# A change to a kernel

A Trainium2 kernel in Tile. Each change is traced through the code before it is run; then its result is given, and at the end why.

## The inputs

From the reference program:

~~~python
D_MODEL = 1024
BATCH = 1
SEQ = 512
DEPTH = 2
DEC_BATCH = 8
DEC_SEQ = 1
PAST_LEN = 1024
PAGE_SIZE = 128
D_FF = 2816
CONV_CH = D_MODEL // 2
CONV_A_WIDTH = 31
LRU_CH = D_MODEL // 2
LRU_BLOCKS = 8
LRU_BLOCK = LRU_CH // LRU_BLOCKS
CONV_B_WIDTH = 4
LRU_C = 8.0
ATT_HEADS = 8
ATT_HD = 64
ATT_VD = 2 * ATT_HD
N_MEM = 256
XATT_HEADS = 4
XATT_HD = D_MODEL // XATT_HEADS
Q_BLOCK = 128
N_EVEN = (DEPTH + 1) // 2
N_ODD = DEPTH // 2
EPS = 1e-6
NEG_INF = -1e30
kernel_name = 'hybrid_conformer_rglru_diffattn_step'
~~~

The reference program's inputs, by name, type and shape:

~~~text
x_prompt: float32 [1, 512, 1024]
x_sample: float32 [8, 1, 1024]
state_conv_a: float32 [1, 8, 30, 512]
state_conv_b: float32 [1, 8, 3, 512]
state_lru: float32 [1, 8, 512]
cache_k: float32 [1, 80, 128, 8, 128]
cache_v: float32 [1, 80, 128, 8, 128]
cache_mem_k: float32 [2, 8, 256, 4, 256]
cache_mem_v: float32 [2, 8, 256, 4, 256]
page_table: int32 [8, 8]
mem_prompt: float32 [1, 256, 1024]
ffn1_g: float32 [2, 1024]
ffn1_w_in: float32 [2, 1024, 5632]
ffn1_w_out: float32 [2, 2816, 1024]
mix_g: float32 [2, 1024]
even_w_in: float32 [1, 1024, 2048]
conv_a_w: float32 [1, 31, 512]
conv_a_b: float32 [1, 512]
conv_a_ln_g: float32 [1, 512]
conv_a_ln_b: float32 [1, 512]
conv_b_w: float32 [1, 4, 512]
conv_b_b: float32 [1, 512]
lru_w_a: float32 [1, 8, 64, 64]
lru_b_a: float32 [1, 512]
lru_w_x: float32 [1, 8, 64, 64]
lru_b_x: float32 [1, 512]
lru_lambda: float32 [1, 512]
even_w_out: float32 [1, 1024, 1024]
attn_w_in: float32 [1, 1024, 3072]
lam_q1: float32 [1, 64]
lam_k1: float32 [1, 64]
lam_q2: float32 [1, 64]
lam_k2: float32 [1, 64]
attn_subln_g: float32 [1, 128]
attn_w_out: float32 [1, 1024, 1024]
xattn_g: float32 [2, 1024]
xattn_w_q: float32 [2, 1024, 1024]
xattn_w_kv: float32 [2, 1024, 2048]
xattn_w_out: float32 [2, 1024, 1024]
ffn2_g: float32 [2, 1024]
ffn2_w_in: float32 [2, 1024, 5632]
ffn2_w_out: float32 [2, 2816, 1024]
final_g: float32 [1024]
~~~

## The kernel

This version passes the check below. Parts that the changes do not touch are left out, as marked.

~~~python
import math
from contextlib import ExitStack
import concourse.bass as bass
import concourse.tile as tile
from concourse import mybir
from concourse.masks import make_identity
F32 = mybir.dt.float32
R32 = mybir.dt.float32r
BF16 = mybir.dt.bfloat16
I32 = mybir.dt.int32
AF = mybir.ActivationFunctionType
OP = mybir.AluOpType
AX = mybir.AxisListType
P = 128
D = 1024
KT = 8
T = 512
NS = 8
TT = T + NS
# ... lines 20 to 43 left out
def halves(ap, n):
    return ap.rearrange("p (s n) -> p s n", s=2, n=n)
class Weights:
# ... lines 47 to 53 left out
        t = self.raw_pool.tile([P, KT, P], F32, name="wraw", tag="wraw")
# ... lines 55 to 62 left out
        hi = self.split_pool.tile([P, KT, P], R32, name="whi", tag="whi")
# ... lines 64 to 71 left out
    def prime(self, ahead=None):
        self.load()
        while self.n_split < min(len(self.plan), self.at + 1 + (self.ahead_split if ahead is None else ahead)):
# ... lines 75 to 82 left out
class Background:
# ... lines 84 to 87 left out
    def step(self):
        self.busy = True
        c = None
        while self.gens and c is None:
# ... lines 92 to 97 left out
    def tick(self, us):
# ... lines 99 to 104 left out
        while self.budget > 0:
            c = self.step()
            if c is None:
# ... lines 108 to 110 left out
    def drain(self):
        while self.step() is not None:
            pass
class Filler:
# ... lines 115 to 118 left out
    def one(self):
        while self.gens:
            try:
                return next(self.gens[0])
            except StopIteration:
                self.gens.pop(0)
        return None
    def fill(self, us):
        self.credit += us
        while self.credit > 0:
            c = self.one()
            if c is None:
                self.credit = 0.0
                return
            self.credit -= c
    def until(self, cond):
        while not cond():
            assert self.one() is not None
    def all(self):
        while self.one() is not None:
            pass
def build(tc, a, outs):
    nc = tc.nc
    (o_yp, o_ys, o_pca, o_pcb, o_plru, o_pk, o_pv, o_pmk, o_pmv,
     o_sca, o_scb, o_slru, o_sk, o_sv) = outs
    ctx = ExitStack()
    V, S, G, PE = nc.vector, nc.scalar, nc.gpsimd, nc.tensor
    bg = Background()
    cst = ctx.enter_context(tc.tile_pool(name="cst", bufs=1))
    res = ctx.enter_context(tc.tile_pool(name="res", bufs=1))
# ... lines 149 to 159 stand in the diff
    def wsrc(w, r0, nk, c0):
        return w[r0:r0 + nk * P, c0:c0 + P].rearrange("(k p) c -> p k c", p=P)
    def unit(key, w, r0, nk, c0, whole=False):
        plan.append((key, wsrc(w, r0, nk, c0), nk, whole))
    CHUNKS = [(0, 8), (8, 8), (16, 6)]
    CHUNKS_LAST = [(16, 6), (0, 8), (8, 8)]
    PLAIN = {"f1_0": (0, 1, 2, 8, 16), "f2_0": (0, 1, 2, 8, 16), "f1_1": (0, 8, 16)}
    LAG = 2
    def plan_ffn(tag, win, wout, chunks=CHUNKS, plain=None):
        for f0, nf in chunks:
            for f in range(f0, f0 + nf):
                whole = plain is not None and f not in plain
                unit((tag, "g", f), win, 0, KT, f * P, whole)
                unit((tag, "u", f), win, 0, KT, FF + f * P, whole)
            for o in range(KT):
                unit((tag, "o", f0, o), wout, f0 * P, nf, o * P)
    def plan_sq(tag, w, n=KT, o0=0, whole=False):
        for o in range(o0, n):
            unit((tag, o), w, 0, KT, o * P, whole)
    plan_ffn("f1_0", a["ffn1_w_in"][0], a["ffn1_w_out"][0], plain=PLAIN["f1_0"])
    for i in range(4):
        unit(("z", i), a["even_w_in"][0], 0, KT, i * P)
        unit(("z", 4 + i), a["even_w_in"][0], 0, KT, (4 + i) * P)
    for i in range(8, 16):
        unit(("z", i), a["even_w_in"][0], 0, KT, i * P)
    plan_sq("kv0", a["xattn_w_kv"][0], 16, whole=True)
    plan_sq("mo0", a["even_w_out"][0], 2)
    plan_sq("kv1", a["xattn_w_kv"][1], KV1_EARLY, whole=True)
# ... lines 188 to 195 left out
    for h in range(KT):
        unit(("ak", h), a["attn_w_in"][0], 0, KT, D + h * P)
        unit(("av", h), a["attn_w_in"][0], 0, KT, 2 * D + h * P)
# ... lines 199 to 207 left out
    ones = cst.tile([P, P], F32, name="ones")
    V.memset(ones, 1.0)
    eps_t = cst.tile([P, 1], F32, name="eps_t")
    V.memset(eps_t, EPS)
# ... lines 212 to 226 left out
    lamT = prmB[:, 24:28]
    cbW = prmB[:, 28:44]
    sublnG = prmB[:, 44:45]
    class Norm:
        def __init__(self, which, l, hilo=True, seven=None):
            self.which, self.l, self.hilo, self.seven = which, l, hilo, seven
            self.act, self.done = [], set()
            self.ss = res.tile([P, TT], F32, name="ssum", tag="ssum", bufs=1)
            self._rstd = res.tile([P, TT], F32, name="rstd", tag="rstd", bufs=1)
        def tile_(self, k, c0=0, c1=TT):
            self.parts(k, c0, c1)
            self.square(k, c0, c1)
            if self.seven and k % 2:
                for _ in self.seven.operands(self, k // 2):
                    pass
        def parts(self, k, c0=0, c1=TT):
            x = xT[k][:, c0:c1]
            if self.hilo:
                if len(self.act) == k:
                    self.act.append((acts.tile([P, TT], R32, name="ah", tag="ah"),
                                     acts.tile([P, TT], R32, name="al", tag="al")))
                ah, al = self.act[k]
                g = gcol(self.which, self.l, k)
                S.activation(ah[:, c0:c1], x, AF.Copy, scale=g)
                V.scalar_tensor_tensor(al[:, c0:c1], x, g, f32(ah[:, c0:c1]), op0=OP.mult, op1=OP.subtract)
        def square(self, k, c0=0, c1=TT):
            x = xT[k][:, c0:c1]
            if k == 0:
# ... lines 255 to 261 stand in the diff
                todo = [r for r in ((0, T), (T, TT)) if r not in self.done and c0 <= r[0] and r[1] <= c1]
                if len(todo) == 2:
                    todo = [(0, TT)]
                for r in todo:
                    self._finish(*r)
                    self.done.add(r)
                self.done.add((c0, c1))
# ... lines 269 to 279 stand in the diff
        hi, lo = hl
        ah, al = act
        for m, (w, x) in enumerate(((hi, ah), (hi, al), (lo, ah))):
            for s in range(2):
                PE.matmul(p[:, s, :n], w[:, j, :], x[:, s * n:(s + 1) * n],
                          start=first and m == 0, stop=last and m == 2)
        us = 6 * n / 2340.0
        bg.tick(us)
        return us
    def mm3(p, hl, act, n, ks=None):
        ks = list(range(len(act)) if ks is None else ks)
        for j, k in enumerate(ks):
            mmq(p, hl, act[k], k, n, j == 0, j == len(ks) - 1)
    def mm3_gen(p, hl, act, n):
        for k in range(len(act)):
            yield mmq(p, hl, act[k], k, n, k == 0, k == len(act) - 1)
    def new_pair():
        return (acts.tile([P, TT], R32, name="ah", tag="ah"), acts.tile([P, TT], R32, name="al", tag="al"))
    def split(src, c0=0, c1=TT):
        hi, lo = new_pair()
        S.copy(hi[:, c0:c1], src[:, c0:c1])
        V.tensor_sub(lo[:, c0:c1], src[:, c0:c1], f32(hi[:, c0:c1]))
        return hi, lo
    split_act = []
    def split_psum(p, n):
        hi, lo = new_pair()
        split_act.append(S.copy(halves(hi[:, :2 * n], n), p[:, :, :n]))
        V.tensor_sub(halves(lo[:, :2 * n], n), p[:, :, :n], halves(f32(hi[:, :2 * n]), n))
        return hi, lo
    def scaled(p, rstd, name, out=None):
        n = rstd.shape[-1] // 2
        t = t2(name) if out is None else out
        V.tensor_mul(halves(t[:, :2 * n], n), p[:, :, :n], halves(rstd, n))
        return t
    class Seven:
# ... lines 315 to 317 left out
        def operands(self, nrm, j):
            e, o = xT[2 * j], xT[2 * j + 1]
            ge, go = (gcol(nrm.which, nrm.l, k) for k in (2 * j, 2 * j + 1))
            sc = self.pool.tile([P, 5, H2], F32, name="tsc", tag="tsc")
            xo = t2("xo")
            S.activation(sc[:, 0::4, :], e.rearrange("p (s n) -> p s n", s=2), AF.Copy, scale=ge)
            S.activation(xo, o, AF.Copy, scale=go)
            yield
            b22 = xo[:, H2:]
            V.tensor_sub(sc[:, 0, :], sc[:, 4, :], sc[:, 0, :])
            V.tensor_sub(sc[:, 1:3, :], sc[:, 0::4, :], b22[:, None, :].to_broadcast([P, 2, H2]))
            V.tensor_add(sc[:, 3, :], xo[:, :H2], sc[:, 1, :])
            yield
            hi = self.pool.tile([P, 4, H2], R32, name="th", tag=f"th{j}")
            lo = self.pool.tile([P, 4, H2], R32, name="tl", tag=f"tl{j}")
# ... lines 333 to 335 left out
        def prep(self, tag, f, out):
# ... lines 337 to 340 left out
            def pair(tag, pool, shape, bufs=None):
                kw = {} if bufs is None else {"bufs": bufs}
                return tuple(pool.tile(shape, R32, name=tag[0] + x, tag=tag[1] + x, **kw) for x in ("hi", "lo"))
            s12 = self.pool.tile([P, 2, 4, P], F32, name="sums", tag="sums", bufs=2)
            gh, gl = (wspl.tile([P, KT, P], R32, name=x, tag=x) for x in ("whi", "wlo"))
# ... lines 346 to 352 left out
            h12, l12 = pair("ss", self.pool, [P, 2, 4, P], 3)
# ... lines 354 to 356 left out
            V.tensor_add(s43[:, 0], a12, s12[:, 1])
            S.copy(h12[:, 1], s12[:, 1])
            yield
            V.tensor_sub(l12, s12, f32(h12))
            V.tensor_sub(s43[:, 1], a21, a11)
            h43, l43 = pair("ss", self.pool, [P, 2, 4, P], 3)
            S.copy(h43[:, 0], s43[:, 0])
            yield
            S.copy(h43[:, 1], s43[:, 1])
            yield
            V.tensor_sub(l43, s43, f32(h43))
            h22, l22 = pair("ww", self.pool, [P, 4, P], 2)
            S.copy(h22, a22)
            V.tensor_sub(l22, a22, f32(h22))
            out.update(a11=(gh[:, 0::2, :], gl[:, 0::2, :]), a12=(gh[:, 1::2, :], gl[:, 1::2, :]), a22=(h22, l22),
                       s1=(h12[:, 0], l12[:, 0]), s2=(h12[:, 1], l12[:, 1]),
                       s4=(h43[:, 0], l43[:, 0]), s3=(h43[:, 1], l43[:, 1]))
        def product(self, dst, w, ops, first):
            with (tc.issue_after(self.last) if self.last else ExitStack()):
                for j in range(4):
                    xh, xl = ops(j)
                    for m, (wt, x) in enumerate(((w[0], xh), (w[0], xl), (w[1], xh))):
                        e = PE.matmul(dst[:, :H2], wt[:, j, :], x, start=first and j == 0 and m == 0,
                                      stop=j == 3 and m == 2, skip_group_check=True)
            self.last = e.ins
            bg.tick(12 * H2 / 2340.0)
        def run(self, nrm, w, step, before):
            def b(k, s):
# ... lines 385 to 392 stand in the diff
            self.product(A, w["a11"], b(0, 0), True)
            S.copy(g[:, lower], A)
            before()
            step()
            self.product(B, w["s1"], t(0), True)
            S.copy(u[:, upper], B)
            step()
            self.product(C, w["a12"], b(1, 0), True)
            V.tensor_add(g[:, lower], g[:, lower], C)
            step()
            self.product(A, w["s2"], t(1), False)
            S.copy(g[:, upper], A)
            step()
            self.product(B, w["s4"], b(1, 1), False)
            V.tensor_add(g[:, upper], g[:, upper], B)
            V.tensor_mul(g, g, r)
            step()
            self.product(E, w["a22"], t(3), True)
            S.activation(g, g, AF.Silu)
            step()
            self.product(A, w["s3"], t(2), False)
            S.copy(u[:, lower], A)
            V.tensor_add(u[:, upper], u[:, upper], A)
            V.tensor_add(u[:, lower], u[:, lower], E)
            step()
            def rest():
                V.tensor_mul(u, g, u)
                return split(u)
            return rest
    def ffn7(tag, nrm, post, seven, chunks=CHUNKS, first=iter(())):
        plain = PLAIN[tag]
        for ci, (f0, nf) in enumerate(chunks):
            hs, after = [], []
            def rest():
                while after:
                    hs.append(after.pop(0)())
            def outs():
                ws.prime(0)
                for _ in range(6):
                    yield
                ws.prime(1)
            w = None
            for f in range(f0, f0 + nf):
                nxt, todo = {}, first
                def step():
                    next(todo, None)
                if f in plain:
# ... lines 440 to 454 stand in the diff
                        u = t2("u")
                        V.tensor_mul(halves(u, H2), halves(g, H2), pu[:, :, :H2])
                        return split(u)
                    after.append(last)
                else:
                    todo = seven.prep(tag, f + 1, nxt) if f + 1 < f0 + nf else outs()
                    after.append(seven.run(nrm, w, step, rest))
                if todo is not first:
                    for _ in todo:
                        pass
                w = nxt
            rest()
            r = nrm.rstd()
            for o in range(KT):
                p = ps()
                mm3(p, ws.next((tag, "o", f0, o)), hs, H2)
                t = scaled(p, r, "t")
                V.scalar_tensor_tensor(xT[o], t, 0.5, xT[o], op0=OP.mult, op1=OP.add)
                if ci == len(chunks) - 1:
                    post(o)
    def ffn(tag, nrm, post, chunks=CHUNKS, lag=None):
        act = nrm.act
        for ci, (f0, nf) in enumerate(chunks):
            cols = T if lag and ci < LAG else TT
            n = cols // 2
            if lag and ci == LAG:
                lag()
            hs = []
            for f in range(f0, f0 + nf):
                pg = ps()
                mm3(pg, ws.next((tag, "g", f)), act, n)
                pu = ps()
                mm3(pu, ws.next((tag, "u", f)), act, n)
                g = scaled(pg, nrm.rstd(0, cols), "g")
                S.activation(g[:, :cols], g[:, :cols], AF.Silu)
                u = scaled(pu, nrm.rstd(0, cols), "u")
# ... lines 491 to 493 left out
            for o in range(KT):
                p = ps()
                mm3(p, ws.next((tag, "o", f0, o)), hs, n)
                x = halves(xT[o][:, :cols], n)
# ... lines 498 to 500 left out
    def to_rows(srcs, dst):
        for c, s in enumerate(srcs):
            n = s.shape[-1]
            PE.transpose(dst[:n, c // 4, (c % 4) * P:(c % 4 + 1) * P], s, ident)
    def row_scale(nrm, out, mult):
        r = nrm.rstd(0, TT) if (0, TT) in nrm.done else nrm.rstd(0, T)
# ... lines 507 to 510 left out
    scrK = [drp.tile([D, 256], F32, name=f"scrK{l}") for l in range(2)]
    scrV = [drp.tile([256, D], F32, name=f"scrV{l}") for l in range(2)]
    scrM = drp.tile([D, 256], F32, name="scrM")
# ... lines 514 to 543 left out
    with ExitStack() as ctx1:
        sp = ctx1.enter_context(tc.tile_pool(name="start", bufs=1))
# ... lines 546 to 548 left out
        ctx2 = ExitStack()
        sp = ctx2.enter_context(tc.tile_pool(name="xin", bufs=1))
        rg = sp.tile([72, P], F32, name="rg")
        for n, (nm, r) in enumerate((("ffn1_g", 16), ("mix_g", 16), ("xattn_g", 16), ("ffn2_g", 16), ("final_g", 8))):
# ... lines 553 to 555 left out
        for tb in range(4):
            xi = sp.tile([P, D], F32, name=f"xin{tb}")
            nc.sync.dma_start(xi, a["x_prompt"][0, tb * P:(tb + 1) * P, :])
            xin.append(xi)
        xis = sp.tile([NS, D], F32, name="xis")
        S.dma_start(xis, a["x_sample"][:, 0, :])
        ws.load()
        pg = ps()
        PE.transpose(pg[:, 0, :72], rg, ident[:72, :72])
        for k in range(KT):
            PE.transpose(pg[:, 1, k * NS:(k + 1) * NS], xis[:, k * P:(k + 1) * P], ident[:NS, :NS])
        V.tensor_copy(gains, pg[:, 0, :72])
        for k in range(KT):
            S.copy(xT[k][:, T:], pg[:, 1, k * NS:(k + 1) * NS])
        n0 = Norm("ffn1", 0)
        px = [ps() for _ in range(4)]
# ... lines 572 to 574 left out
        ws.prime(0)
        for k in range(KT):
            e = (V.tensor_copy if k // 2 % 2 == 0 else S.copy)(xT[k][:, :T], px[k // 2][:, k % 2, :])
            n0.parts(k)
        with tc.issue_after(e.ins):
            ws.prime(1)
        for k in range(KT):
            n0.square(k)
        ctx2.close()
        r = 0
        for nm in ("conv_a_b", "conv_a_ln_g", "conv_a_ln_b", "conv_b_b", "lru_b_a", "lru_b_x", "lru_lambda"):
            G.dma_start(rb[r:r + 4], a[nm][0].rearrange("(r c) -> r c", c=P))
            r += 4
        G.dma_start(rb[28:44], a["conv_b_w"][0].rearrange("t (r c) -> (t r) c", c=P))
        G.dma_start(rb[44:45], a["attn_subln_g"])
        G.dma_start(rc, a["conv_a_w"][0].rearrange("t (r c) -> (t r) c", c=P))
        G.dma_start(rh, a["state_lru"][0].rearrange("b (r c) -> (b r) c", c=P))
        def start_params():
            yield 10.0
            pg = ps()
            PE.transpose(pg[:, 0, :45], rb, ident[:45, :45])
            PE.transpose(pg[:, 0, 64:188], rc, ident[:124, :124])
            PE.transpose(pg[:, 0, 192:224], rh, ident[:32, :32])
            V.tensor_copy(prmB, pg[:, 0, :45])
            V.tensor_copy(cw.rearrange("p t i -> p (t i)"), pg[:, 0, 64:188])
            V.tensor_copy(h0T.rearrange("p b i -> p (b i)"), pg[:, 0, 192:224])
            yield 0.1
        bg.rate = 0.3
# ... lines 603 to 610 stand in the diff
            return acts.tile([P, TT], F32, name="big" + tag, tag=tag)
        with tc.tile_pool(name="mix0", bufs=1) as mp:
            us = mp.tile([P, 4, NS, W_A], F32, name="us")
            rs = mp.tile([P, 4, NS, 4], F32, name="rs")
            ue = mp.tile([P, 4, 30 + T], F32, name="ue")
            re = mp.tile([P, 4, 3 + T], F32, name="re")
            mem = mp.tile([P, 2, D], F32, name="mem")
            S.dma_start(mem, a["mem_prompt"][0].rearrange("(t p) d -> p t d", p=P))
            hist = mp.tile([120, 2, 512], F32, name="hist", tag="stg")
            G.dma_start(hist, a["state_conv_a"][0].rearrange("(q b) t c -> (b t) q c", q=2))
            histb = mp.tile([24, 512], F32, name="histb", tag="stgb")
            G.dma_start(histb, a["state_conv_b"][0].rearrange("b t c -> (b t) c"))
            gws = []
            for nm in ("lru_w_a", "lru_w_x"):
                gw = mp.tile([P, 4, P], F32, name=nm, tag="gw")
                G.memset(gw, 0.0)
                for half in range(2):
                    src = a[nm][0].rearrange("(i s) p c -> s p i c", s=2)[half]
                    G.dma_start(gw[64 * half:64 * half + 64, :, 64 * half:64 * half + 64], src)
                gh = mp.tile([P, 4, P], R32, name=nm + "h")
                gl = mp.tile([P, 4, P], R32, name=nm + "l")
                S.copy(gh, gw)
                V.tensor_sub(gl, gw, f32(gh))
                gws.append((gh, gl))
            G.dma_start(o_sca[0, :, 0:29, :], a["state_conv_a"][0][:, 1:30, :])
            G.dma_start(o_scb[0, :, 0:2, :], a["state_conv_b"][0][:, 1:3, :])
            V.memset(ue[:, :, 0:30], 0.0)
            V.memset(re[:, :, 0:3], 0.0)
# ... lines 639 to 658 left out
            acc, mix = [big("ah") for _ in range(4)], [None] * 8
            prod = mp.tile([P, NS, W_A], F32, name="prod")
            def conv(ii):
                for i in ii:
                    S.activation(acc[i][:, :T], ue[:, i, 0:T], AF.Identity, scale=cw[:, 0, i:i + 1],
                                 bias=caB[:, i:i + 1])
# ... lines 665 to 676 left out
            for i in range(4):
                pv = ps()
                mm3(pv, ws.next(("z", i)), act, H2)
                val = scaled(pv, nrm.rstd(), "val")
                pgt = ps()
                mm3(pgt, ws.next(("z", 4 + i)), act, H2)
                gt = scaled(pgt, nrm.rstd(), "gt")
# ... lines 684 to 689 left out
            for i in range(4):
                p = ps()
                mm3(p, ws.next(("z", 8 + i)), act, H2)
                t = scaled(p, nrm.rstd(), "br")
# ... lines 694 to 717 left out
            ge = [big("ah") for _ in range(4)]
            hl = mp.tile([P, 4, 1 + NS], F32, name="hl")
            def lru():
                yield from decay()
                xr = [big("al") for _ in range(4)]
                gr = [big("ah") for _ in range(4)]
                gi = [big("al") for _ in range(4)]
                for i in range(4):
                    S.activation(xr[i][:, :T], re[:, i, 0:T], AF.Identity, scale=cbW[:, i:i + 1], bias=cbB[:, i:i + 1])
                    V.tensor_scalar(xr[i][:, T:], rs[:, i, :, 0], cbW[:, i:i + 1], cbB[:, i:i + 1],
                                    op0=OP.mult, op1=OP.add)
                for i0 in (0, 2):
# ... lines 730 to 737 left out
                    for i in (i0, i0 + 1):
                        xh, xl = split(xr[i])
                        yield 2.0
                        for (gh, gl), dst, bias in ((gws[0], gr, lbA), (gws[1], gi, lbX)):
                            p = ps()
                            mmq(p, (gh, gl), (xh, xl), i, H2, True, True)
                            S.activation(halves(dst[i], H2), p[:, :, :H2], AF.Sigmoid, bias=bias[:, i:i + 1])
                yield 1.0
                for i in range(4):
                    q = t2("q")
                    S.activation(q, gr[i], AF.Exp, scale=cc[:, i:i + 1])
                    S.activation(gr[i], gr[i], AF.Tanh, scale=ch[:, i:i + 1])
# ... lines 750 to 753 left out
                    S.activation(gr[i], gr[i], AF.Relu, scale=-1.0)
                    S.activation(em, em, AF.Identity, scale=-1.0, bias=1.0)
# ... lines 756 to 771 left out
            def norm_a():
                def channel_mean(src):
                    s1 = t2("cm")
# ... lines 775 to 778 left out
                    for s in range(2):
                        PE.matmul(p[:, s, :H2], ones, s1[:, s * H2:(s + 1) * H2], start=True, stop=True)
                    return p
                p = channel_mean(acc)
                sq = [big("al") for _ in range(4)]
                for i in range(4):
                    V.scalar_tensor_tensor(halves(acc[i], H2), p[:, :, :H2], -1.0 / 512, halves(acc[i], H2),
                                           op0=OP.mult, op1=OP.add)
                    S.activation(sq[i], acc[i], AF.Square)
                p = channel_mean(sq)
                sd = t2("lsd")
                S.activation(halves(sd, H2), p[:, :, :H2], AF.Ln, bias=eps_t, scale=1.0 / 512)
                S.activation(sd, sd, AF.Exp, scale=-0.5)
                for i in range(4):
                    V.tensor_mul(acc[i], acc[i], sd)
                    S.activation(acc[i], acc[i], AF.Silu, scale=lnG[:, i:i + 1], bias=lnB[:, i:i + 1])
                    mix[i] = split(acc[i])
                    yield 1.0
            def both(x, y):
# ... lines 798 to 807 left out
            bg.add(both(lru(), conv((2, 3))))
            for i in range(4):
                p = ps()
                mm3(p, ws.next(("z", 12 + i)), act, H2)
                scaled(p, nrm.rstd(), "bg", out=ge[i])
            for _ in mem_kv(0, memT, mp, range(16)):
# ... lines 814 to 817 left out
            for o in range(2):
                p = ps()
                hl_ = ws.next(("mo0", o))
                for j, k in enumerate((4, 5, 6, 7)):
                    mmq(p, hl_, mix[k], k, H2, j == 0, False)
# ... lines 823 to 825 left out
            for _ in mem_kv(1, memT, mp, range(KV1_EARLY)):
                pass
            for o in range(KT):
                if o < 2:
                    p, hl_ = early[o]
                    for k in range(4):
                        mmq(p, hl_, mix[k], k, H2, False, k == 3)
                else:
                    p = ps()
                    mm3(p, ws.next(("mo0", o)), mix, H2)
                V.tensor_add(halves(xT[o], H2), p[:, :, :H2], halves(xT[o], H2))
# ... lines 837 to 867 left out
    class Pages:
# ... lines 869 to 873 left out
        def less(self, pool):
            self.slots, self.k = [x for x in self.slots[self.k:] + self.slots[:self.k] if x[0] is not pool], 0
# ... lines 876 to 879 left out
        def next(self):
            while self.n < min(len(self.loads), self.at + len(self.slots)):
                pool, bufs = self.slots[self.k]
                self.k = (self.k + 1) % len(self.slots)
                t = pool.tile([P, D], F32, name="page", tag="pg", bufs=bufs)
# ... lines 885 to 896 left out
    def small_linear(inp, units, pool, pages):
# ... lines 898 to 900 left out
        for o, (_, nk) in enumerate(units):
# ... lines 902 to 911 left out
        rows = pool.tile([P, D], F32, name="rows", tag="pr", bufs=PRB)
# ... lines 913 to 932 left out
    def rows_to_dram(qs, pool, name):
        p = ps()
        to_rows([qs[:, f, :] for f in range(KT)], p)
        r = pool.tile([NS, D], F32, name="qrow", tag="pr", bufs=PRB)
        S.copy(r.rearrange("p (s n) -> p s n", s=2), p[:NS])
        d = drp.tile([NS, D], F32, name=name)
        G.dma_start(d, r)
        return d
    def av_rows_to_features(p, dst, g, pool, by_head):
        rows = pool.tile([P, D], F32, name="rows", tag="pr", bufs=PRB)
# ... lines 943 to 965 left out
    def xattn_sample(l, qs, pool, dst, pages):
# ... lines 967 to 969 left out
        for b, t in MEM_BT:
            if t == 0:
                bq = pool.tile([P, D], F32, name="bq", tag="bq")
                G.dma_start(bq, qd[b:b + 1, :].to_broadcast([P, D]))
            kt = pages.next()
            for h in range(4):
                c = slice(h * 256, (h + 1) * 256)
                pr = pool.tile([P, 256 if l == 0 else D], F32, name="prx", tag="prx" if l == 0 else "pr",
# ... lines 978 to 986 left out
        pr = pool.tile([32, D], F32, name="xpr", tag="pr", bufs=PRB)[:, :256]
        V.reduce_max(st[:, 0:1], p[:32, 0, :256], axis=AX.X)
        V.tensor_scalar(st[:, 1:2], st[:, 0:1], -1.0 / 16, None, op0=OP.mult)
        S.activation(pr, p[:32, 0, :256], AF.Exp, bias=st[:, 1:2], scale=1.0 / 16, accum_out=st[:, 2:3])
# ... lines 991 to 1020 left out
    class XHead:
# ... lines 1022 to 1033 left out
        def scores(self):
# ... lines 1035 to 1048 left out
            for qb in range(4):
                S.activation(pr[:, qb, :], pv[:, qb, :], AF.Exp, bias=st[:, 1, qb:qb + 1],
                             scale=self.rs16[:, qb:qb + 1], accum_out=st[:, 2, qb:qb + 1])
# ... lines 1052 to 1082 left out
    class OutProj:
# ... lines 1084 to 1093 left out
        def finish(self):
            for o in range(KT):
# ... lines 1096 to 1100 left out
                x = halves(xT[o][:, :T], 256)
                V.tensor_add(x, p[:, :, :256], x)
                self.post(o, 0, T)
    def xattn(l, nrm, nnext, pool, cols, on_q, extra, first):
        act, n = nrm.act, cols // 2
# ... lines 1106 to 1108 left out
        def proj(h):
            pair = []
            for f in (2 * h, 2 * h + 1):
                p = ps()
                yield from mm3_gen(p, ws.next((f"xq{l}", f)), act, n)
                if f == 0:
                    nrm.rstd(0, cols)
# ... lines 1116 to 1118 left out
        for h in range(4):
            if h < first:
                for _ in proj(h):
# ... lines 1122 to 1129 left out
        row_scale(nrm, rs16, 1.0 / 16)
# ... lines 1131 to 1144 left out
    def xattn0(nrm, nnext):
        with tc.tile_pool(name="xa0", bufs=2) as pool:
            qs = pool.tile([P, KT, NS], F32, name="qs", tag="qs", bufs=1)
            os_ = pad32(pool, "pad")
            def on_q(f, p):
                V.tensor_mul(qs[:, f, :], p[:, 1, H2 - NS:H2], nrm.rstd()[:, T:])
# ... lines 1151 to 1166 left out
            xattn(0, nrm, nnext, pool, TT, on_q, extra, XF0)
# ... lines 1168 to 1179 left out
        V.memset(ind[64 * m:64 * m + 64, m:m + 1], 1.0)
    idx = cst.tile([P, 64], I32, name="idx")
    lamc = cst.tile([P, 4], F32, name="lamc")
    gsub = cst.tile([P, 1], F32, name="gsub")
    V.tensor_scalar(gsub, sublnG, 1.0 - LAM_INIT, None, op0=OP.mult)
    with tc.tile_pool(name="l1c", bufs=1) as lp:
        jp = lp.tile([P, P], F32, name="jp")
        G.iota(jp, pattern=[[1, P]], base=0, channel_multiplier=-1, allow_small_or_imprecise_dtypes=True)
        V.tensor_scalar(maskb, jp, 0.0, NEG, op0=OP.is_gt, op1=OP.mult)
        pr_ = lp.tile([P, 1], F32, name="pr_")
        G.iota(pr_, pattern=[[0, 1]], base=0, channel_multiplier=1, allow_small_or_imprecise_dtypes=True)
        pti = lp.tile([P, 64], I32, name="pti")
        G.dma_start(pti, a["page_table"].rearrange("b j -> (b j)")[None, :].to_broadcast([P, 64]))
        ptf = lp.tile([P, 64], F32, name="ptf")
        V.tensor_copy(ptf, pti)
        V.tensor_scalar(idx, ptf, 128.0, pr_, op0=OP.mult, op1=OP.add)
        lq = lp.tile([P, 4, 64], F32, name="lq")
        for j, nm in enumerate(("lam_q1", "lam_k1", "lam_q2", "lam_k2")):
            G.dma_start(lq[:, j, :], a[nm].to_broadcast([P, 64]))
        for j in range(2):
            V.tensor_mul(lq[:, 2 * j, :], lq[:, 2 * j, :], lq[:, 2 * j + 1, :])
            V.reduce_sum(lamc[:, j:j + 1], lq[:, 2 * j, :], axis=AX.X)
        S.activation(lamc[:, 0:2], lamc[:, 0:2], AF.Exp)
        V.tensor_sub(lamc[:, 2:3], lamc[:, 1:2], lamc[:, 0:1])
        V.tensor_scalar(lamc[:, 2:3], lamc[:, 2:3], -LAM_INIT, None, op0=OP.add)
        V.memset(lamc[0:32, 3:4], 1.0)
        V.tensor_copy(lamc[32:64, 3:4], lamc[32:64, 2:3])
    neglam = lamc[:, 2:3]
# ... lines 1208 to 1217 stand in the diff
        kc = a["cache_k"][0].rearrange("n p h d -> (n p) (h d)")
        vc = a["cache_v"][0].rearrange("n p h d -> (n p) (h d)")
        def pload(src, b, j):
            def f(t):
                G.indirect_dma_start(out=t, out_offset=None, in_=src,
                                     in_offset=bass.IndirectOffsetOnAxis(ap=idx[:, b * 8 + j:b * 8 + j + 1], axis=0))
            return f
        att = pool.tile([P, KT, NS], F32, name="atts", tag="atts", bufs=1)
        pn = pool.tile([P, KT, NS], F32, name="pn", tag="pn", bufs=1)
        order = []
        for g in range(2):
            bj = [(b, j) for b in range(4 * g, 4 * g + 4) for j in range(8)]
            order.append(bj)
        seq = [("k", 0)] * 32 + [("k", 1)] * K1
        nk, nv = 32 - K1, 32
        while nk or nv:
            if nk:
                seq.append(("k", 1))
                nk -= 1
            for _ in range(V_PER_K):
                if nv:
                    seq.append(("v", 0))
                    nv -= 1
        seq += [("v", 1)] * 32
        its = {(c, g): iter(order[g]) for c in "kv" for g in range(2)}
        pages.add([pload(kc if x[0] == "k" else vc, *next(its[x])) for x in seq])
        page_order()
        w_all = [None, None]
        def k_steps(g):
# ... lines 1247 to 1250 left out
            for b, j in order[g]:
                if j == 0:
                    bq = pool.tile([P, D], F32, name="bq", tag="bq")
                    G.dma_start(bq, qd[b:b + 1, :].to_broadcast([P, D]))
                kt = pages.next()
                pr = pool.tile([P, D], F32, name="pr", tag="pr", bufs=PRB)
# ... lines 1257 to 1261 left out
        def softmax(g):
# ... lines 1263 to 1281 left out
            S.activation(pm, p[:64], AF.Exp, bias=nm_, scale=0.125, accum_out=l_)
            S.activation(pnew, snew, AF.Exp, bias=nm_, scale=0.125)
# ... lines 1284 to 1322 left out
        held = 0.0
        for x in seq:
# ... lines 1325 to 1337 left out
            yield (C_V if c is None else c) + held
# ... lines 1339 to 1349 left out
        PE.matmul(p[:, 0, 0:64], ones, pn_, start=True, stop=True)
        yield 0.5
        S.activation(pn_, p[:, 0, 0:64], AF.Sqrt, bias=eps_t, scale=1.0 / P)
# ... lines 1353 to 1355 left out
    def layer1(nrm, nx, nf, sp):
        act = nrm.act
# ... lines 1358 to 1362 left out
        def sample_norm(which, xs):
            sq = sp.tile([P, KT, NS], F32, name="sqs", tag="sqs", bufs=1)
            s8 = sp.tile([P, 2, NS], F32, name="s8", tag="s8", bufs=1)
            V.tensor_mul(sq, xs, xs)
            V.reduce_sum(s8[:, 0, :], sq.rearrange("p k b -> p b k"), axis=AX.X)
            yield 0.7
            p = ps()
            PE.matmul(p[:, 0, 0:NS], ones, s8[:, 0, :], start=True, stop=True)
            yield 0.7
            S.activation(s8[:, 1, :], p[:, 0, 0:NS], AF.Sqrt, bias=eps_t, scale=1.0 / D)
# ... lines 1373 to 1382 left out
        for f0, nf_ in CHUNKS_LAST[:LAG]:
            for c0 in (0, FF):
                late.append([(wsrc(a["ffn2_w_in"][1], 0, KT, c0 + (f0 + f) * P), KT) for f in range(nf_)])
            late.append([(wsrc(a["ffn2_w_out"][1], f0 * P, nf_, o * P), nf_) for o in range(KT)])
# ... lines 1387 to 1402 left out
        with tc.tile_pool(name="at1", bufs=2) as pool:
            rs8 = pool.tile([P, 4], F32, name="rs8", tag="rs8", bufs=1)
            q = []
            for h in range(KT):
                p = ps()
                mm3(p, ws.next(("aq", h)), act, H2)
                r = nrm.rstd()
                q.append(split_psum(p, H2))
                last_act = split_act[-1].ins
                V.tensor_mul(qs[:, h, :], p[:, 1, H2 - NS:H2], r[:, T:])
                if h == 1:
                    row_scale(nrm, rs8, 0.125)
# ... lines 1415 to 1424 left out
            def kv_gen():
                for h in range(KT):
                    p = ps()
                    for c in mm3_gen(p, ws.next(("ak", h)), act, H2):
                        due()
                        yield c
                    k_ = scaled(p, nrm.rstd(), "k")
# ... lines 1432 to 1444 left out
                    for c in mm3_gen(p, ws.next(("av", h)), act, H2):
                        due()
                        yield c
                    v_ = scaled(p, nrm.rstd(), "v")
# ... lines 1449 to 1475 left out
            def A(h, qb):
# ... lines 1477 to 1480 left out
                for x, (qi, ki) in enumerate(((0, 0), (0, 1), (1, 0))):
                    for m in range(2):
                        r = slice(64 * m, 64 * m + 64)
# ... lines 1484 to 1492 left out
                for m in range(2):
                    S.activation(pr[:, m, :nk], p[:, m, :nk], AF.Exp, bias=st[:, 1, m:m + 1], scale=sc8,
# ... lines 1495 to 1497 left out
                S.activation(pr[:, 1, :nk], pr[:, 1, :nk], AF.Copy, scale=st[:, 4, 0:1])
# ... lines 1499 to 1501 left out
            def B(h, qb):
# ... lines 1503 to 1517 left out
            def C(h):
                vp = kvs.pop(h)[1]
                po = ps()
                for kt in range(4):
                    mv = {part: wt[part][:, 4 * kt if kt < 3 else 7:3 * kt + 4 if kt < 3 else 8, :].rearrange("p j q -> p (j q)") for part in "hl"}
                    for x, (vi, part) in enumerate(((0, "h"), (0, "l"), (1, "h"))):
                        PE.matmul(po[:, 0, kt * P:], vp[:, vi, kt, :], mv[part], start=kt == 0 and x == 0,
                                  stop=kt == 3 and x == 2, skip_group_check=True)
                sq = t2("sq")
                S.activation(sq[:, :T], po[:, 0, :], AF.Square)
                state["av"] = (po, sq)
            def E(h):
                po, sq = state.pop("av")
                PE.matmul(po[:, 1, :], ones, sq[:, :T], start=True, stop=True)
                S.activation(sq[:, :T], po[:, 1, :], AF.Ln, bias=eps_t, scale=1.0 / P)
                S.activation(sq[:, :T], sq[:, :T], AF.Exp, scale=-0.5)
                V.tensor_mul(sq[:, :T], sq[:, :T], po[:, 0, :])
                hi, lo = new_pair()
                S.activation(hi[:, :T], sq[:, :T], AF.Copy, scale=gsub)
                V.scalar_tensor_tensor(lo[:, :T], sq[:, :T], gsub, f32(hi[:, :T]), op0=OP.mult, op1=OP.subtract)
                q[h] = None
                O.append((hi, lo))
            with tc.issue_after(last_act):
                S.preload_act_table_set("natural_log_exp_and_others")
            N = 4 * KT
            for n in range(N + 1):
                h, qb = divmod(n, 4)
                if n < N:
# ... lines 1546 to 1548 left out
                    A(h, qb)
                fl.fill(F1)
                if n > 0:
                    B(*divmod(n - 1, 4))
                fl.fill(F2)
                if n > 0 and n % 4 == 0:
                    C(n // 4 - 1)
                fl.fill(F2)
                if n > 4 and n % 4 == 1:
                    E(n // 4 - 1)
            fl.fill(1.0)
            E(KT - 1)
# ... lines 1561 to 1563 left out
        with tc.tile_pool(name="xa1", bufs=2) as pool, tc.tile_pool(name="pgx", bufs=2) as px:
# ... lines 1565 to 1568 left out
        def lag():
            bg.drain()
            for src, dst in ((ks, o_sk), (vs, o_sv)):
                p = ps()
                to_rows([src[:, f, :] for f in range(KT)], p)
                r = sp.tile([NS, D], F32, name="qrow", tag="pr", bufs=PRB)
# ... lines 1575 to 1581 left out
        def catch_up():
            yield from sample_norm("ffn2", xs)
            hpad = pad32(pages.slots[0][0], "hpad")
            for n, (f0, nf_) in enumerate(CHUNKS_LAST[:LAG]):
                g = yield from small_linear(pad, late[3 * n], sp, pages)
                u = yield from small_linear(pad, late[3 * n + 1], sp, pages)
                S.activation(g[:, :nf_], g[:, :nf_], AF.Silu)
# ... lines 1589 to 1597 left out
    nl = Norm("final", 0, hilo=False)
    with ExitStack() as ctx2:
        sp = ctx2.enter_context(tc.tile_pool(name="smp", bufs=2))
        lag, pages = layer1(nmix, nx, nf, sp)
        pages.more(ctx2.enter_context(tc.tile_pool(name="late", bufs=2)), PGL)
# ... lines 1603 to 1605 left out
        def post(o):
# ... lines 1607 to 1610 left out
            if o < KT - 1:
                nl.tile_(o)
                e = S.activation(xg[o], xT[o], AF.Copy, scale=gcol("final", 0, o))
                if o == 1:
                    with tc.issue_after(e.ins):
                        S.preload_act_table_set("sqrt_and_others")
# ... lines 1617 to 1619 left out
    with tc.tile_pool(name="fin", bufs=2) as pool:
        sq7 = t2("sq7")
        S.activation(sq7, xT[KT - 1], AF.Square)
        r5 = pool.tile([P, 5], F32, name="r5", bufs=1)
        V.memset(r5, 1.0)
        toks = [slice(tb * P, (tb + 1) * P) for tb in range(4)] + [slice(T, TT)]
        pss = ps()
        def sums(src, first):
            for tb in range(5):
                n = P if tb < 4 else NS
                PE.matmul(pss[:n, tb // 4, tb % 4:tb % 4 + 1], src[:, toks[tb]], ones[:, 0:1],
                          start=first and tb % 4 == 0, stop=not first, skip_group_check=True)
        def rows(tb):
            p = ps()
            to_rows([xg[k][:, toks[tb]] for k in range(KT)], p)
            return p
        sums(nl.ss, True)
        p = rows(4)
        ys = pool.tile([NS, 2, 512], F32, name="ys", bufs=1)
        V.tensor_copy(ys, p[:NS])
        sums(sq7, False)
        S.activation(r5[:, 0:4], pss[:, 0, 0:4], AF.Sqrt, bias=eps_t, scale=1.0 / D)
        S.activation(r5[:NS, 4:5], pss[:NS, 1, 0:1], AF.Sqrt, bias=eps_t[:NS], scale=1.0 / D)
        V.reciprocal(r5, r5)
        for tb in range(4):
            p = rows(tb)
            for s in range(2):
                y = pool.tile([P, 512], F32, name="y", tag="y", bufs=8)
                if tb % 2 == 0:
                    V.tensor_scalar(y, p[:, s], r5[:, tb:tb + 1], None, op0=OP.mult)
                else:
                    S.activation(y, p[:, s], AF.Copy, scale=r5[:, tb:tb + 1])
# ... lines 1652 to 1657 stand in the diff
        'conv_a_w', 'conv_a_b', 'conv_a_ln_g', 'conv_a_ln_b', 'conv_b_w', 'conv_b_b', 'lru_w_a', 'lru_b_a',
        'lru_w_x', 'lru_b_x', 'lru_lambda', 'even_w_out', 'attn_w_in', 'lam_q1', 'lam_k1', 'lam_q2', 'lam_k2',
        'attn_subln_g', 'attn_w_out', 'xattn_g', 'xattn_w_q', 'xattn_w_kv', 'xattn_w_out', 'ffn2_g', 'ffn2_w_in',
        'ffn2_w_out', 'final_g']
_OUTS = [((1, 512, 1024), 'float32'), ((8, 1, 1024), 'float32'), ((1, 1, 30, 512), 'float32'),
         ((1, 1, 3, 512), 'float32'), ((1, 1, 512), 'float32'), ((1, 1, 512, 8, 128), 'float32'),
         ((1, 1, 512, 8, 128), 'float32'), ((2, 1, 256, 4, 256), 'float32'), ((2, 1, 256, 4, 256), 'float32'),
         ((1, 8, 30, 512), 'float32'), ((1, 8, 3, 512), 'float32'), ((1, 8, 512), 'float32'),
         ((1, 8, 1, 8, 128), 'float32'), ((1, 8, 1, 8, 128), 'float32')]
def kernel(**inputs):
    import numpy as _np
    import concourse.bacc as _bacc
    from concourse.bass_utils import run_bass_kernel_spmd as _run
    nc = _bacc.Bacc("TRN2", target_bir_lowering=False, num_devices=1)
    arrays, args = {}, {}
    for name in _INS:
        a = _np.asarray(inputs[name])
        arrays[f"in_{name}_dram"] = _np.ascontiguousarray(a)
        args[name] = nc.dram_tensor(f"in_{name}_dram", a.shape, mybir.dt.from_np(a.dtype), kind="ExternalInput").ap()
    outs = [nc.dram_tensor(f"out_{i}_dram", shape, mybir.dt.from_np(_np.dtype(dtype)), kind="ExternalOutput").ap()
            for i, (shape, dtype) in enumerate(_OUTS)]
    with tile.TileContext(nc) as tc:
        build(tc, args, outs)
    r = _run(nc, [arrays], core_ids=[0])
    got = [_np.asarray(r.results[0][f"out_{i}_dram"]) for i in range(len(_OUTS))]
    return tuple(g.reshape(s).astype(d, copy=False) for g, (s, d) in zip(got, _OUTS))
~~~

## The check

Each version is built for the chip and then run in the instruction-level simulator with its race detector on. The run must end, and the outputs must be finite and agree with the reference within bounds. A version can fail by a data race, a semaphore race, a deadlock, NaN or inf, wrong values, a read of memory that it has not written, or a refusal by the build. The simulator fills memory that was never written with NaN and refuses most reads of bytes that still belong to an earlier tile. Tile gives a tile its slot at its first write; tiles of one tag take their slots in the order in which the code first writes them, while other ready work may be reordered; a deadlock over slots is found when the kernel is built.

## Change 1, to the kernel above

~~~diff
--- before.py
+++ after.py
@@ -149,11 +149,22 @@
     acts = ctx.enter_context(tc.tile_pool(name="acts", bufs=AB))
     wrawp = ctx.enter_context(tc.tile_pool(name="wrawp", bufs=4))
     wspl = ctx.enter_context(tc.tile_pool(name="wspl", bufs=WB))
-    psp = ctx.enter_context(tc.tile_pool(name="psp", bufs=4, space=bass.MemoryType.PSUM))
+    psum = {"ctx": ExitStack()}
+    def banks(single):
+        psum["ctx"].close()
+        psum["ctx"] = ExitStack()
+        psum["two"] = psum["ctx"].enter_context(
+            tc.tile_pool(name="psp", bufs=2 if single else 4, space=bass.MemoryType.PSUM))
+        psum["one"] = None
+        if single:
+            psum["one"] = psum["ctx"].enter_context(tc.tile_pool(name="ps1", bufs=4, space=bass.MemoryType.PSUM))
+    banks(False)
     drp = ctx.enter_context(tc.tile_pool(name="drp", bufs=1, space=bass.MemoryType.DRAM))
     tmp = ctx.enter_context(tc.tile_pool(name="tmp", bufs=TB))
     def ps():
-        return psp.tile([P, 2, 512], F32, name="ps", tag="ps")
+        return psum["two"].tile([P, 2, 512], F32, name="ps", tag="ps")
+    def ps1():
+        return psum["one"].tile([P, 512], F32, name="p1", tag="p1")
     def t2(name="t2"):
         return tmp.tile([P, TT], F32, name=name, tag="t2")
     plan = []
@@ -255,7 +266,10 @@
                 S.activation(self.ss[:, c0:c1], x, AF.Square)
             else:
                 sq = t2("sq")
-                S.activation(sq[:, c0:c1], x, AF.Square)
+                e = S.activation(sq[:, c0:c1], x, AF.Square)
+                if k == KT - 1 and self.hilo and c1 > T - 1 and c0 == 0:
+                    with tc.issue_after(e.ins):
+                        S.preload_act_table_set("natural_log_exp_and_others")
                 V.tensor_add(self.ss[:, c0:c1], self.ss[:, c0:c1], sq[:, c0:c1])
         def rstd(self, c0=0, c1=TT):
             if (c0, c1) not in self.done and (0, TT) not in self.done:
@@ -269,11 +283,16 @@
             return self._rstd[:, c0:c1]
         def _finish(self, c0, c1):
             n = (c1 - c0) // 2
-            p = ps()
+            sd = t2("sd")
+            both = None if psum["one"] else ps()
             for s in range(2):
-                PE.matmul(p[:, s, :n], ones, self.ss[:, c0 + s * n:c0 + (s + 1) * n], start=True, stop=True)
-            sd = t2("sd")
-            S.activation(halves(sd[:, c0:c1], n), p[:, :, :n], AF.Ln, bias=eps_t, scale=1.0 / D)
+                c = slice(c0 + s * n, c0 + (s + 1) * n)
+                p = ps1() if both is None else both[:, s]
+                PE.matmul(p[:, :n], ones, self.ss[:, c], start=True, stop=True)
+                if both is None:
+                    S.activation(sd[:, c], p[:, :n], AF.Ln, bias=eps_t, scale=1.0 / D)
+            if both is not None:
+                S.activation(halves(sd[:, c0:c1], n), both[:, :, :n], AF.Ln, bias=eps_t, scale=1.0 / D)
             S.activation(self._rstd[:, c0:c1], sd[:, c0:c1], AF.Exp, scale=-0.5)
     H2 = TT // 2
     def mmq(p, hl, act, j, n, first, last):
@@ -385,8 +404,9 @@
                 return lambda j: tuple(x[:, s * H2:(s + 1) * H2] for x in nrm.act[2 * j + k])
             def t(i):
                 return lambda j: tuple(x[:, i, :] for x in self.T[j])
-            pa, pc = ps(), ps()
-            A, B, C, E = (p[:, s, :H2] for p in (pa, pc) for s in range(2))
+            A, B = ps1()[:, :H2], ps1()[:, :H2]
+            pc = ps()
+            C, E = (pc[:, s, :H2] for s in range(2))
             g, u = t2("g"), t2("u")
             lower, upper = slice(0, H2), slice(H2, TT)
             r = nrm.rstd()
@@ -440,15 +460,16 @@
                     pg = ps()
                     for _ in mm3_gen(pg, ws.next((tag, "g", f)), nrm.act, H2):
                         step()
-                    g = scaled(pg, nrm.rstd(), "g")
-                    S.activation(g, g, AF.Silu)
                     wu = ws.next((tag, "u", f))
                     if f + 1 < f0 + nf and f + 1 not in plain:
                         for _ in first:
                             pass
                         todo = seven.prep(tag, f + 1, nxt)
                     pu = ps()
-                    for _ in mm3_gen(pu, wu, nrm.act, H2):
+                    for j, _ in enumerate(mm3_gen(pu, wu, nrm.act, H2)):
+                        if j == (4 if f == f0 else 0):
+                            g = scaled(pg, nrm.rstd(), "g")
+                            S.activation(g, g, AF.Silu)
                         step()
                     rest()
                     def last(g=g, pu=pu):
@@ -603,8 +624,10 @@
         bg.add(start_params())
         nmix = Norm("mix", 0)
         seven = Seven(ctx1.enter_context(tc.tile_pool(name="seven", bufs=1)))
+        banks(True)
         ffn7("f1_0", n0, nmix.tile_, seven, first=(x for j in range(KT // 2) for x in seven.operands(n0, j)))
         bg.drain()
+        banks(False)
     def even_mixer(nrm, post):
         act = nrm.act
         def big(tag):
@@ -1208,10 +1231,12 @@
     rowco = lamc[:64, 3:4]
     with tc.tile_pool(name="seven", bufs=1) as pool:
         seven = Seven(pool)
+        banks(True)
         n1 = Norm("ffn1", 1, seven=seven)
         ffn7("f2_0", nf, n1.tile_, seven, first=(x for j in range(KT // 2) for x in seven.operands(nf, j)))
         nmix = Norm("mix", 1)
         ffn7("f1_1", n1, nmix.tile_, seven)
+        banks(False)
     def self_attn_sample(qs, ks, vs, pool, dst, ready, pages, page_order):
         qd = rows_to_dram(qs, pool, "qad")
         yield 1.0
@@ -1652,6 +1677,7 @@
                 nc.sync.dma_start(o_yp[0, toks[tb], s * 512:(s + 1) * 512], y)
         V.tensor_scalar(ys, ys, r5[:NS, 4:5], None, op0=OP.mult)
         S.dma_start(o_ys[:, 0, :], ys.rearrange("p s n -> p (s n)"))
+    psum["ctx"].close()
     ctx.close()
 _INS = ['x_prompt', 'x_sample', 'state_conv_a', 'state_conv_b', 'state_lru', 'cache_k', 'cache_v', 'cache_mem_k',
         'cache_mem_v', 'page_table', 'mem_prompt', 'ffn1_g', 'ffn1_w_in', 'ffn1_w_out', 'mix_g', 'even_w_in',
~~~

### Trace

1. The hunks, in order.
 a. `psp` (4 slots of `[P, 2, 512]` in PSUM) becomes `banks(single)`: either 4 double tiles, or 2 double tiles (tag `ps`) plus 4 single tiles (`ps1`, tag `p1`).
 b. `Norm.square` adds an activation-table preload on ScalarE after the last square.
 c. `_finish` uses two `ps1()` tiles when the single pool exists, and allocates `sd` first.
 d. `Seven.run` takes A and B from `ps1`, and C and E from one `ps()`.
 e. The plain path in `ffn7` moves the read of `pg` (`scaled`, Silu) into the `pu` loop at j = 4 or j = 0.
 f. `banks(True)`/`banks(False)` go around the first `ffn7`, then around `f2_0` and `f1_1`. A final `psum["ctx"].close()` is added.

2. PSUM space. A double tile is 2 x 512 x 4 = 4096 bytes, two banks. `banks(False)`: 4 x 2 = 8 banks. `banks(True)`: 2 x 2 + 4 x 1 = 8 banks. The Trainium skill's PSUM page gives 8 banks of 2 KiB, so both exactly fill. Each switch closes the old stack first, so the two layouts never coexist. The first `banks(False)` closes an empty stack.

3. Pool order. `psp` is closed while `tmp`, `start` and `seven`, opened later, are still open. Is that allowed? Within PSUM the closings are last-in-first-out: `ps1`, then `psp`. The out-of-order partners are SBUF and DRAM pools in other spaces. The printed lines do not show whether the builder insists on one order across spaces, so this stays a small open risk.

4. Tiles live across a switch. Before the first `banks(True)`, the `px` tiles have been copied to `xT` by `e = (V.tensor_copy ...)`, and `pg` was read by `V.tensor_copy(gains, ...)`. `start_params` calls `ps()` only when run, so it gets the current pool, and `bg.drain()` stands before the first `banks(False)`. `n0` and `nf` finish inside their own `ffn7`. Around the second pair no drain is printed. Whether a background generator still holds a PSUM tile there depends on left-out lines (1151 to 1166, 1168 to 1179) and cannot be settled.

5. Slots on the plain path. `PLAIN["f1_0"]` and `PLAIN["f2_0"]` contain 0, 1, 2 consecutively, and `ps` now has 2 slots. First-write order is pg0, pu0, pg1, pu1, pg2, pu2.
 f=0: pg0 takes slot 0, pu0 slot 1. At j=4, `g = scaled(pg, nrm.rstd(), "g")` reads pg0. Its `rstd` runs `_finish`, whose matmuls go to `p1` tiles, so no third `ps` slot is needed. `last` is deferred with pu0 unread.
 f=1: pg1 takes slot 0 after g0's multiply. pu1 needs a free slot: slot 0 is held by pg1 until g1's multiply, and slot 1 by pu0, whose only reader `V.tensor_mul(halves(u, H2), halves(g, H2), pu[:, :, :H2])` is traced by `rest()` after the whole pu1 loop. Is this a cycle?

6. Testing that cycle. The reader of pu0 depends on pu0's finished matmuls, on g0 after Silu, and on a `t2` slot for u0. None is a product of pu1. The t2 order puts g1 before u0, since g1 is traced at j=0 of the pu1 loop. g1 reads pg1, complete without pu1. Any `xo` tile from `seven.operands` between them is made and consumed by ScalarE and VectorE from `xT`, without PE. So while the pu1 matmuls lack a slot, g1 and then u0 are ready work, and the scheduler may issue them ahead. Slot 0 is released by g1's multiply and pu1 starts. The code's order is tight, but no dependency closes a loop.

7. f=2 repeats this: pu2 waits for the slot of pg2 or of pu1, read by g2 and by u1. Here `todo` is `seven.prep`, which takes `whi`/`wlo` slots that may wait for PE to finish with weights. g2 and u1 take only `t2`, and u1's split takes `ah`/`al`. The printed lines of prep use pool tags `sums`, `shi`/`slo`, `whi`/`wlo` and the weight tags, not `t2`. Blocked prep instructions therefore do not bar u1. `wu` is obtained before prep's tiles, as before. Lines 346 to 352 are left out.

8. A background tile in the middle: the `pg` of `start_params` is one `ps` tile, written by three transposes and read by three VectorE copies. If its place is after pg1, it waits for the release of pg1 or pu0, which step 6 shows reachable, and its own readers wait on nothing later. It closes.

9. f=3 enters `Seven.run`. A is written first in a `p1` slot, then `before()` traces the reader of pu2, and only afterwards does `self.product(C, ...)` first write `pc`. pg2 was read in the pu2 loop, so `pc` has a slot. C is read by `V.tensor_add(g[:, lower], g[:, lower], C)` and E by the last add inside `run`, so f=4's `pc` never depends on deferred work. In `rest` of `run` only SBUF is read. Each `run` uses two of four `p1` slots, all read within it. At f=7, `rest()` follows, then each output tile `p` is read at once by `scaled`. Chunks at 8 and 16 have one plain f each, followed by `run`. `PLAIN["f1_1"]` has no neighbours.

10. Accumulation. `self.product(A, w["s2"], t(1), False)` adds onto A from the first product. The skill's PSUM page says a `first_mm` clears the whole bank's bits on the written quadrants. A and B now lie in separate one-bank tiles, and C and E in the two banks of `pc` (`pc[:, s, :H2]`). B's start does not touch A, and E's start does not touch C. A is a slice of the tile: 260 columns of 512, 1040 bytes, inside a bank. The reads before the adding products are ordered against them by Tile.

11. `_finish` under `banks(True)`: H2 = 260, slices [0:260] and [260:520]. Each `p1` tile gets one `start=True, stop=True` matmul and one Ln into `sd[:, c]`, so all 520 columns of `sd` are written before the Exp reads them. Under `banks(False)`, `both[:, s]` gives `[P, 512]` and `p[:, :n]` is the same region as before, read once. The ones matmul between open `pu` matmuls uses another bank, so pu's bits are safe.

12. The moved `g`. The generator yields 8 times, so j = 4 and j = 0 are both reached and `g` is bound before `def last(g=g, pu=pu)`. On f = f0 the value 4 holds also for f = 8 and 16. A stale `g` is impossible, since the assignment happens in every plain iteration. pg is complete once its own loop has ended.

13. Does the preload damage results? It follows `e.ins` on ScalarE, and the same call is already used with `"natural_log_exp_and_others"`. The skill's ScalarE page warns that a function missing from the active set gives garbage silently, but says a back-end pass puts a load before every activation that needs one. So a following Silu or Square is served. The edge runs from an earlier ScalarE instruction to a later one that names no tile and so waits for no slot, which makes no cycle. `c1 > T - 1 and c0 == 0` merely chooses full or prompt-only calls, and `hilo=False` leaves the final norm out.

14. Weighing. No fault is established. The riskiest access is the first write of pu1 with two `ps` slots. It closes because pg1's reader g1 and pu0's reader in `last` depend on nothing in pu1 and `_finish` has moved to `p1`. The next risks are unseen background tiles across the second switch and the pool closing order. A deadlock is the likeliest failure if the scheduler cannot bring g1 or u0 forward. The forecast is a pass.

Verdict before the run: it passes the check (chance of passing: 73 in 100).

### Result

The version passed the check. It also gave the right result on a Trainium2 chip.

## Why change 1 passed

A near version deadlocked:

~~~text
DeadlockException: Deadlock detected!
Tile ps_425 (needed by I-426, InstMatmult from kernel.py::287) is waiting for a slot of tag 'ps' (without tag= or offset=, a tile's tag is its name) of pool 'psp' (bufs=2); all of that tag's slots are held by ps_291, ps_390.
Tile whi_455 (needed by I-457, InstTensorCopy from kernel.py::65) is waiting for a slot of tag 'whi' (without tag= or offset=, a tile's tag is its name) of pool 'wspl' (bufs=2); all of that tag's slots are held by whi_292, whi_386.
[cut]
~~~

From that version to this one:

~~~diff
--- before.py
+++ after.py
@@ -156,4 +156,5 @@
         psum["two"] = psum["ctx"].enter_context(
             tc.tile_pool(name="psp", bufs=2 if single else 4, space=bass.MemoryType.PSUM))
+        psum["one"] = None
         if single:
             psum["one"] = psum["ctx"].enter_context(tc.tile_pool(name="ps1", bufs=4, space=bass.MemoryType.PSUM))
@@ -283,9 +284,14 @@
         def _finish(self, c0, c1):
             n = (c1 - c0) // 2
-            p = ps()
+            sd = t2("sd")
+            both = None if psum["one"] else ps()
             for s in range(2):
-                PE.matmul(p[:, s, :n], ones, self.ss[:, c0 + s * n:c0 + (s + 1) * n], start=True, stop=True)
-            sd = t2("sd")
-            S.activation(halves(sd[:, c0:c1], n), p[:, :, :n], AF.Ln, bias=eps_t, scale=1.0 / D)
+                c = slice(c0 + s * n, c0 + (s + 1) * n)
+                p = ps1() if both is None else both[:, s]
+                PE.matmul(p[:, :n], ones, self.ss[:, c], start=True, stop=True)
+                if both is None:
+                    S.activation(sd[:, c], p[:, :n], AF.Ln, bias=eps_t, scale=1.0 / D)
+            if both is not None:
+                S.activation(halves(sd[:, c0:c1], n), both[:, :, :n], AF.Ln, bias=eps_t, scale=1.0 / D)
             S.activation(self._rstd[:, c0:c1], sd[:, c0:c1], AF.Exp, scale=-0.5)
     H2 = TT // 2
~~~

The pass holds at the first `rstd` in `ffn7`. `banks(True)` leaves `psp` two slots. At f = 0 `pg` and `pu` hold both when, at j = 4 of the `pu` loop, `g = scaled(pg, nrm.rstd(), "g")` calls `_finish`. `pg` is freed only by that multiply, which needs `_rstd`. So `_finish` must not need a third `ps` slot: `both = None if psum["one"] else ps()` and `p = ps1() if both is None else both[:, s]` send its matmuls to the four-slot `ps1`.

The near version still had `p = ps()` there. Counted from its hunk header, kernel.py::287 is the `PE.matmul` of the old `_finish`: ps_425 waits while ps_291 and ps_390, likely `pg` and `pu`, hold both slots. The cycle is slot, `_finish`, `_rstd`, `scaled`, slot. The `whi_455` wait is likely a consequence: weight slots stay held while later matmuls queue behind I-426.

The rule is in the code and the message: a tile needed to produce an operand of a slot's only releasing reader cannot wait for that slot. Before the change, four slots and a read of `pg` before `pu` protected it. `psum["one"] = None` keeps the test valid after `banks(False)`.

The trace in hindsight. The forecast was right. Step 5 decided it: `_finish` writes `p1` tiles, "so no third `ps` slot is needed". That is exactly the near version's deadlock. Step 14 ranked pu1's first write above it and named the `_finish` move as part of its closure; the run shows the `_finish` tile was the place that broke.

The pass settles for this build the open doubts of step 3 (pool closing order), step 4 (background tiles across the second switch), and steps 6 to 8 (slot order). Step 4 rested on left-out lines. Step 7 leaned on unprinted lines of `prep`. Step 8's placement of `start_params` also depends on the left-out body of `tick`.

To carry over. When a change cuts a tag's slots or delays a tile's read, list the tiles live at that read and check that no helper producing its other operand, here `_finish` behind `nrm.rstd()`, first needs a slot of the same tag.
